# Decoder layer: three attention kinds, convolutional gated feed-forward, per-layer embedding gate

A Trainium2 kernel in Tile, and a series of changes to it. Each change is traced through the code, then its result is given.

The kernel runs one layer on 512 tokens of width 1024: `norm_tile` writes the gain-scaled, transposed input into `Th` and `Tl`, and eight head pairs of kinds A, B and C are projected by `in_pair` and attended by `attention`. Each fp32 operand of these projections is split into a high and a low part, and `mm3` sums three matmuls into a PSUM bank, while ScalarE, VectorE and GpSimd do the splits, biases and softmax. Weights stream through the tags `wraw`, `whi` and `wlo` of pool `pi`, which closes after the last input projection so that `w3` can use its bytes for `h` and the later weights; attention tiles live in pool `p1`, called `ap`. Output projection, a feed-forward part with a three-tap convolution, and a gated embedding follow. Semaphores come from the tracked reads and writes of each tile, and a tile waits for a free slot of its tag.

## The inputs

The reference program's inputs, by name, type and shape:

~~~text
x: float32 [1, 512, 1024]
p: float32 [1, 1, 512, 256]
ln_mix: float32 [1, 1024]
w_in: float32 [1, 1024, 3590]
qk_gain: float32 [1, 6, 64]
lam_params: float32 [1, 4, 64]
subln_gain: float32 [1, 64]
fgate_bias: float32 [1, 6]
rel_bias: float32 [1, 6, 257]
w_out: float32 [1, 1024, 1024]
ln_ffn: float32 [1, 1024]
w_up: float32 [1, 1024, 5632]
conv_w: float32 [1, 3, 5632]
conv_b: float32 [1, 5632]
w_down: float32 [1, 2816, 1024]
ln_ple: float32 [1, 1024]
w_ple_gate: float32 [1, 1024, 1024]
w_ple_proj: float32 [1, 256, 1024]
~~~

## The kernel

This version passes the check below.

~~~python
from contextlib import ExitStack
import concourse.bass as bass
import concourse.tile as tile
from concourse import mybir
from concourse.masks import make_identity
from concourse._compat import with_exitstack
F32 = mybir.dt.float32
F32R = mybir.dt.float32r
BF16 = mybir.dt.bfloat16
AF = mybir.ActivationFunctionType
ALU = mybir.AluOpType
AX = mybir.AxisListType
P = 128
D = 1024
S = 512
NT = S // P
KD = D // P
HD = 64
FF = 2816
NF = FF // P
PLE = 256
EPS = 1e-6
NEG = -1e30
CLIP = 128
NREL = 2 * CLIP + 1
LAM0 = 0.2
SLOPES = [2.0 ** (-8.0 * (h + 1) / 4) for h in range(4)]
IN_COLS = 3590
@with_exitstack
def kernel_body(ctx: ExitStack, tc: tile.TileContext, x, p, ln_mix, w_in, qk_gain,
                             lam_params, subln_gain, fgate_bias, rel_bias, w_out, ln_ffn, w_up,
                             conv_w, conv_b, w_down, ln_ple, w_ple_gate, w_ple_proj, out):
    nc = tc.nc
    x = x[0]
    p = p[0, 0]
    out = out[0]
    w_in, w_out, w_up, w_down = w_in[0], w_out[0], w_up[0], w_down[0]
    w_ple_gate, w_ple_proj = w_ple_gate[0], w_ple_proj[0]
    def f32(ap):
        return ap.bitcast(F32)
    cp = ctx.enter_context(tc.tile_pool(name="cp", bufs=1))
    dp = ctx.enter_context(tc.tile_pool(name="dp", bufs=1, space=bass.MemoryType.DRAM))
    ps = ctx.enter_context(tc.tile_pool(name="ps", bufs=1, space=bass.MemoryType.PSUM))
    def bank(tag, name):
        return ps.tile([P, 512], F32, tag=tag, bufs={"z": 2, "s": 2, "t": 3, "o": 1}[tag], name=name)
    Th = [cp.tile([P, 4, S], F32R, tag=f"Th{g}", name=f"Th{g}") for g in range(2)]
    Tl = [cp.tile([P, 4, S], F32R, tag=f"Tl{g}", name=f"Tl{g}") for g in range(2)]
    ident = cp.tile([P, P], F32, tag="ident", name="ident")
    make_identity(nc, ident)
    nhalf = cp.tile([P, 8], F32, tag="nhalf", name="nhalf")
    nc.vector.memset(nhalf, -0.5)
    onec = cp.tile([P, 1], F32, tag="onec", name="onec")
    nc.vector.memset(onec, 1.0)
    rstd = cp.tile([P, NT, 4], F32, tag="rstd", name="rstd")
    nc.scalar.preload_act_table_set("natural_log_exp_and_others")
    cols0 = cp.tile([P, 96], F32, tag="cols0", name="cols0")
    cols1 = cp.tile([P, 96], F32, tag="cols1", name="cols1")
    def load_gain(pool, tag, bufs, vec, name):
        g = pool.tile([P, D], F32, tag=tag, bufs=bufs, name=name)
        nc.sync.dma_start(out=g, in_=bass.AP(vec.tensor, vec.offset, [[0, P], [1, D]]))
        return g
    pi_cm = tc.tile_pool(name="pi", bufs=1)
    pi = pi_cm.__enter__()
    W = {"pool": pi, "n": 768, "raw": 4, "hi": 8, "lo": 8}
    def load_w(src_fn, nk, m, n, name):
        wp, we = W["pool"], W["n"]
        raw = wp.tile([P, we], F32, tag="wraw", bufs=W["raw"], name=f"{name}_r")
        for dst, src in src_fn(raw):
            nc.sync.dma_start(out=dst, in_=src)
        hi = wp.tile([P, we], F32R, tag="whi", bufs=W["hi"], name=f"{name}_h")
        lo = wp.tile([P, we], F32R, tag="wlo", bufs=W["lo"], name=f"{name}_l")
        hv, lv = (t[:, : nk * n].rearrange("p (k c) -> p k c", k=nk) for t in (hi, lo))
        rv = raw[:, : nk * m].rearrange("p (k c) -> p k c", k=nk)
        nc.scalar.copy(hv[:, :, :m], rv)
        nc.vector.tensor_tensor(out=lv[:, :, :m], in0=rv, in1=f32(hv[:, :, :m]), op=ALU.subtract)
        return hv, lv
    def load_rect(w, k0, nk, c0, ncol, name):
        rows = w[k0 * P : (k0 + nk) * P, c0 : c0 + ncol].rearrange("(k p) c -> p k c", p=P)
        return load_w(lambda raw: [(raw[:, : nk * ncol].rearrange("p (k c) -> p k c", k=nk), rows)],
                      nk, ncol, ncol, name)
    def mm3(acc, ah, al, bh, bl, first, last):
        nc.tensor.matmul(acc, ah, bh, start=first, stop=False)
        nc.tensor.matmul(acc, ah, bl, start=False, stop=False)
        nc.tensor.matmul(acc, al, bh, start=False, stop=last)
    def token_stats(t, src, junk):
        r = rstd[:, t, :]
        nc.scalar.activation(junk, src, AF.Square, accum_out=r[:, 0:1])
        nc.gpsimd.tensor_scalar(r[:, 1:2], r[:, 0:1], 1.0 / D, EPS, ALU.mult, ALU.add)
        nc.gpsimd.tensor_tensor(out=r[:, 2:3], in0=r[:, 1:2], in1=nhalf[:, 0:1], op=ALU.pow)
        nc.gpsimd.tensor_scalar(r[:, 3:4], r[:, 2:3], r[:, 2:3], 1.0 / HD, ALU.mult, ALU.mult)
    def norm_tile(t, src, gain, name, scaled, tmp):
        if scaled:
            token_stats(t, src, tmp(BF16, 2, f"{name}_sq{t}"))
        for g in range(2):
            hn = tmp(F32, 1, f"{name}_hn{t}_{g}")
            c = slice(g * S, (g + 1) * S)
            if scaled:
                nc.vector.scalar_tensor_tensor(hn, src[:, c], rstd[:, t, 2:3], gain[:, c], ALU.mult, ALU.mult)
            else:
                nc.vector.tensor_tensor(out=hn, in0=src[:, c], in1=gain[:, c], op=ALU.mult)
            pt = bank("t", f"{name}_t{t}_{g}")
            for k in range(4):
                nc.tensor.transpose(pt[:, k * P : (k + 1) * P], hn[:, k * P : (k + 1) * P], ident)
            v = pt.rearrange("p (k c) -> p k c", k=4)
            dh = Th[g][:, :, t * P : (t + 1) * P]
            dl = Tl[g][:, :, t * P : (t + 1) * P]
            nc.scalar.copy(dh, v)
            nc.vector.tensor_tensor(out=dl, in0=v, in1=f32(dh), op=ALU.subtract)
        if not scaled:
            token_stats(t, src, tmp(BF16, 2, f"{name}_sq{t}"))
    def tcol(T, k, t):
        return T[k // 4][:, k % 4, t * P : (t + 1) * P]
    p1 = tc.tile_pool(name="p1", bufs=1, side="right")
    ap = p1.__enter__()
    def in_w(c0, stride, ngrp, extra, name):
        n = ngrp * P + extra
        m = ngrp * P
        res = []
        for kk in range(KD // 2):
            def fn(raw):
                v = raw[:, : 2 * m].rearrange("p (k g c) -> p k g c", k=2, g=ngrp)
                return [(v[:, k], bass.AP(w_in.tensor, w_in.offset + (2 * kk + k) * P * IN_COLS + c0,
                                          [[IN_COLS, P], [stride, ngrp], [1, P]])) for k in range(2)]
            hi, lo = load_w(fn, 2, m, n, f"{name}_{kk}")
            if extra:
                src = wfg[:, 2 * kk : 2 * kk + 2, :]
                nc.scalar.copy(hi[:, :, m:n], src)
                nc.vector.tensor_tensor(out=lo[:, :, m:n], in0=src, in1=f32(hi[:, :, m:n]), op=ALU.subtract)
            res.append((hi, lo))
        return res, n
    def load_x(t):
        xt = ap.tile([P, D], F32, tag="o", bufs=4, name=f"x{t}")
        nc.sync.dma_start(out=xt, in_=x[t * P : (t + 1) * P, :])
        return xt
    xs = [load_x(0)]
    g_mix = load_gain(ap, "zn", 2, ln_mix[0], "g_mix")
    first_w = in_w(0, 512, 3, 0, "A0")
    for t in range(1, NT):
        xs.append(load_x(t))
    for t in range(NT):
        norm_tile(t, xs[t], g_mix, "n1", False,
                  lambda dt, m, n: ap.tile([P, S * m], dt, tag="opair", bufs=5, name=n))
    rows0 = ap.tile([P, P], F32, tag="e0", bufs=2, name="rows0")
    rows1 = ap.tile([P, P], F32, tag="e0", bufs=2, name="rows1")
    nc.gpsimd.memset(rows0, 0.0)
    nc.gpsimd.memset(rows1, 0.0)
    for j in range(2):
        nc.sync.dma_start(out=rows0[0:6, j * HD : (j + 1) * HD], in_=qk_gain[0])
        nc.sync.dma_start(out=rows0[6:7, j * HD : (j + 1) * HD], in_=subln_gain)
    nc.sync.dma_start(out=rows0[8:52, :], in_=conv_w[0, 0].rearrange("(f p) -> f p", p=P))
    nc.sync.dma_start(out=rows0[52:96, :], in_=conv_w[0, 1].rearrange("(f p) -> f p", p=P))
    nc.sync.dma_start(out=rows1[8:52, :], in_=conv_w[0, 2].rearrange("(f p) -> f p", p=P))
    nc.sync.dma_start(out=rows1[52:96, :], in_=conv_b[0].rearrange("(f p) -> f p", p=P))
    fgb = ap.tile([P, 6], F32, tag="fgb", name="fgb")
    nc.sync.dma_start(out=fgb, in_=bass.AP(fgate_bias.tensor, fgate_bias.offset, [[0, P], [1, 6]]))
    lam_t = ap.tile([P, 4, HD], F32, tag="e1", bufs=2, name="lam_t")
    nc.sync.dma_start(out=lam_t, in_=bass.AP(lam_params.tensor, lam_params.offset, [[0, P], [HD, 4], [1, HD]]))
    relt = ap.tile([6, NREL], F32, tag="relt", name="relt")
    nc.sync.dma_start(out=relt, in_=rel_bias[0])
    pc = bank("t", "pc")
    nc.tensor.transpose(pc[:, 0:P], rows0, ident)
    nc.tensor.transpose(pc[:, P : 2 * P], rows1, ident)
    nc.vector.tensor_copy(cols0, pc[:, 0:96])
    nc.vector.tensor_copy(cols1, pc[:, P : P + 96])
    gq = cp.tile([P, 8], F32, tag="gq", name="gq")
    nc.gpsimd.tensor_scalar(gq[:, 0:6], cols0[:, 0:6], HD ** -0.5, 1.0, ALU.mult, ALU.mult)
    nc.gpsimd.tensor_scalar(gq[:, 6:7], cols0[:, 6:7], 1.0 - LAM0, 1.0, ALU.mult, ALU.mult)
    lam_p = ap.tile([P, 2, HD], F32, tag="e0", bufs=2, name="lam_p")
    nc.vector.tensor_tensor(out=lam_p[:, 0, :], in0=lam_t[:, 0, :], in1=lam_t[:, 1, :], op=ALU.mult)
    nc.vector.tensor_tensor(out=lam_p[:, 1, :], in0=lam_t[:, 2, :], in1=lam_t[:, 3, :], op=ALU.mult)
    lam_s = ap.tile([P, 4], F32, tag="lams", name="lam_s")
    nc.vector.tensor_reduce(out=lam_s[:, 0:2], in_=lam_p, axis=AX.X, op=ALU.add)
    nc.scalar.activation(lam_s[:, 2:4], lam_s[:, 0:2], AF.Exp)
    nlam = ap.tile([P, 1], F32, tag="nlam", name="nlam")
    nc.vector.tensor_tensor(out=nlam, in0=lam_s[:, 3:4], in1=lam_s[:, 2:3], op=ALU.subtract)
    nc.gpsimd.tensor_scalar(nlam, nlam, -LAM0, 1.0, ALU.add, ALU.mult)
    EU = 640
    rel_x = dp.tile([6, P, 640], F32, tag="rel_x", name="rel_x")
    def rel_tables():
        ec = ap.tile([6, EU - NREL], F32, tag="e2", bufs=2, name="ec")
        nc.vector.memset(ec, 0.0)
        nc.vector.tensor_scalar(ec, ec, relt[:, NREL - 1 : NREL], 1.0, ALU.add, ALU.mult)
        er = ap.tile([6, NREL], F32, tag="e2", bufs=2, name="er")
        rev = bass.AP(relt.tensor, relt.offset + NREL - 1, [relt.ap[0], [-1, NREL]])
        nc.vector.tensor_copy(er, rev)
        rel_d = dp.tile([6, EU], F32, tag="rel_d", name="rel_d")
        nc.sync.dma_start(out=rel_d[:, : EU - NREL], in_=ec)
        nc.sync.dma_start(out=rel_d[:, EU - NREL :], in_=er)
        nc.sync.dma_start(out=rel_x, in_=bass.AP(rel_d.tensor, rel_d.offset, [[EU, 6], [0, P], [1, EU]]))
    dist = ap.tile([P, S], F32, tag="fbias", bufs=3, name="dist")
    nc.gpsimd.iota(dist, [[-1, S]], base=384, channel_multiplier=1, allow_small_or_imprecise_dtypes=True)
    nc.vector.scalar_tensor_tensor(dist, dist, -1.0, dist, ALU.mult, ALU.max)
    bones = ap.tile([P, P], F32, tag="bones", name="bones")
    nc.gpsimd.memset(bones, 0.0)
    nc.gpsimd.memset(bones[0:HD, 0:HD], 1.0)
    nc.gpsimd.memset(bones[HD:P, HD:P], 1.0)
    wfg = ap.tile([P, KD, 6], F32, tag="wfg", name="wfg")
    nc.sync.dma_start(out=wfg, in_=w_in[:, 2432:2438].rearrange("(k p) c -> p k c", p=P))
    fg = ap.tile([P, NT, P], F32, tag="fbias", bufs=3, name="fg")
    nc.vector.memset(fg, 0.0)
    def qk_zn(z, zn, t, name):
        sq = ap.tile([P, 2 * P], F32, tag="sq", bufs=1, name=f"{name}_sq{t}")
        nc.scalar.activation(sq, z[:, 0 : 2 * P], AF.Square)
        rs = ap.tile([P, 8], F32, tag="rs", bufs=3, name=f"{name}_rs{t}")
        nc.vector.tensor_reduce(out=rs[:, 0:4], in_=sq.rearrange("p (g c) -> p g c", c=HD), axis=AX.X, op=ALU.add)
        nc.gpsimd.tensor_scalar(rs[:, 0:4], rs[:, 0:4], rstd[:, t, 3:4], EPS, ALU.mult, ALU.add)
        nc.gpsimd.tensor_tensor(out=rs[:, 4:8], in0=rs[:, 0:4], in1=nhalf[:, 0:4], op=ALU.pow)
        nc.gpsimd.tensor_scalar(rs[:, 4:8], rs[:, 4:8], rstd[:, t, 2:3], 1.0, ALU.mult, ALU.mult)
        nc.vector.tensor_tensor(out=zn[:, t, :].rearrange("p (g c) -> p g c", c=HD),
                                in0=z[:, 0 : 2 * P].rearrange("p (g c) -> p g c", c=HD),
                                in1=rs[:, 4:8].unsqueeze(2).broadcast_to([P, 4, HD]), op=ALU.mult)
    def split_cols(zn, j, g, name):
        pt = bank("t", f"{name}_p")
        for t in range(NT):
            nc.tensor.transpose(pt[:, t * P : (t + 1) * P], zn[:, t, j * P : (j + 1) * P], ident)
        th = ap.tile([P, S], F32R, tag="qkh", bufs=6, name=f"{name}_h")
        tl = ap.tile([P, S], F32R, tag="qkl", bufs=6, name=f"{name}_l")
        nc.scalar.activation(th, pt, AF.Identity, scale=g)
        nc.vector.scalar_tensor_tensor(tl, pt, g, f32(th), ALU.mult, ALU.subtract)
        return th, tl
    def project(ws, n, t, acc):
        for k in range(KD):
            wh, wl = ws[k // 2]
            mm3(acc[:, :n], tcol(Th, k, t), tcol(Tl, k, t), wh[:, k % 2, :], wl[:, k % 2, :], k == 0, k == KD - 1)
    def in_pair(kind, i):
        name = f"{kind}{i}"
        if kind == "A":
            ws, n = first_w if i == 0 else in_w(i * P, 512, 3, 0, name)
        elif kind == "B":
            ws, n = in_w(1280 + i * P, 384, 3, 0, name)
        else:
            ws, n = in_w(2438 + i * P, 384, 3, 0, name)
        gi = {"A": 0, "B": 2, "C": 4}[kind]
        V = ap.tile([P, NT, 2 * P], F32R, tag="V", bufs=3, name=f"{name}_V")
        zn = ap.tile([P, NT, 2 * P], F32, tag="zn", bufs=2, name=f"{name}_zn")
        for t in range(NT):
            z = bank("z", f"{name}_z{t}")
            project(ws, n, t, z)
            vh = bass.AP(V.tensor, V[:, t, :].offset, [V.ap[0], [192, 2], [1, HD]])
            zv = z[:, 2 * P : 3 * P].rearrange("p (g c) -> p g c", c=HD)
            nc.scalar.activation(vh, zv, AF.Copy, scale=rstd[:, t, 2:3])
            nc.vector.scalar_tensor_tensor(V[:, t, HD : HD + P].rearrange("p (g c) -> p g c", c=HD), zv,
                                           rstd[:, t, 2:3], f32(vh), ALU.mult, ALU.subtract)
            qk_zn(z, zn, t, name)
        maps = [split_cols(zn, 0, gq[:, gi : gi + 1], f"{name}_q")
                + split_cols(zn, 1, cols0[:, gi + 1 : gi + 2], f"{name}_k")]
        if kind == "A":
            extra = 6 if i == 0 else 0
            ws, n = in_w(256 + i * P, 512, 2, extra, name + "b")
            zn = ap.tile([P, NT, 2 * P], F32, tag="zn", bufs=2, name=f"{name}_znb")
            for t in range(NT):
                z = bank("z", f"{name}_zb{t}")
                project(ws, n, t, z)
                if extra:
                    nc.vector.scalar_tensor_tensor(fg[:, t, 0:6], z[:, 2 * P : 2 * P + 6], rstd[:, t, 2:3], fgb,
                                                   ALU.mult, ALU.add)
                qk_zn(z, zn, t, name + "b")
            maps.append(split_cols(zn, 0, gq[:, 0:1], f"{name}_q2")
                        + split_cols(zn, 1, cols0[:, 1:2], f"{name}_k2"))
        return maps, V
    fk_d = dp.tile([6, S], F32, tag="fk_d", name="fk_d")
    fq = ap.tile([P, NT, 8], F32, tag="fq", name="fq")
    def forget_cumsum():
        xv = fg[:, :, 0:6]
        fa = ap.tile([P, NT, 6], F32, tag="fa", name="fa")
        nc.vector.scalar_tensor_tensor(fa, xv, -1.0, xv, ALU.mult, ALU.max)
        nc.scalar.activation(fa, fa, AF.Exp, scale=-1.0)
        nc.scalar.activation(fa, fa, AF.Ln, bias=onec)
        nc.vector.scalar_tensor_tensor(xv, xv, 0.0, fa, ALU.min, ALU.subtract)
        pf = bank("t", "pf")
        for t in range(NT):
            nc.tensor.transpose(pf[:, t * P : (t + 1) * P], fg[:, t, :], ident)
        fs = ap.tile([P, S], F32, tag="bias", bufs=3, name="fs")
        ones = ap.tile([P, S], F32, tag="bias", bufs=3, name="f_ones")
        nc.gpsimd.memset(ones, 1.0)
        nc.vector.tensor_tensor_scan(fs, ones, pf, 0.0, ALU.mult, ALU.add)
        nc.sync.dma_start(out=fk_d, in_=fs[0:6, :])
        pq = bank("t", "pq")
        for t in range(NT):
            nc.tensor.transpose(pq[:, t * P : (t + 1) * P], fs[:, t * P : (t + 1) * P], ident)
        nc.vector.tensor_copy(fq[:, :, 0:6], pq.rearrange("p (t c) -> p t c", t=NT)[:, :, 0:6])
    ptc = [[ap.tile([P, S], F32R, tag=f"ptc{a}{b}", name=f"ptc{a}{b}") for b in range(2)] for a in range(1)]
    for a in range(1):
        for b in range(2):
            nc.scalar.activation(ptc[a][b][:, 0:P], ident, AF.Copy, scale=0.0)
    head_no = [0]
    def head_bias(kind, hd):
        tb = ap.tile([P, S], F32, tag="bias", bufs=3, name=f"bias_{kind}{hd}")
        if kind == "A":
            nc.gpsimd.tensor_scalar(tb, dist, -SLOPES[hd], 1.0, ALU.mult, ALU.mult)
        elif kind == "C":
            src = bass.AP(rel_x.tensor, rel_x[hd].offset + P - 1, [[EU - 1, P], [1, S]])
            nc.sync.dma_start(out=tb, in_=src)
        else:
            nc.sync.dma_start(out=tb, in_=bass.AP(fk_d.tensor, fk_d[hd : hd + 1, :].offset, [[0, P], [1, S]]))
        if kind != "B":
            nc.gpsimd.memset(tb[0:HD, S - HD : S], NEG)
            return lambda qb: tb[:, S - (qb + 1) * P : S]
        def get(qb):
            L = (qb + 1) * P
            fb = ap.tile([P, S], F32, tag="fbias", bufs=3, name=f"fb_{hd}_{qb}")
            nc.gpsimd.tensor_scalar(fb[:, :L], tb[:, :L], -1.0, fq[:, qb, hd : hd + 1], ALU.mult, ALU.add)
            nc.gpsimd.affine_select(fb[:, qb * P : L], fb[:, qb * P : L], pattern=[[-1, P]],
                                    compare_op=ALU.is_ge, fill=NEG, base=0, channel_multiplier=1)
            return fb[:, :L]
        return get
    def softmax_map(m, base, qb, bias, name):
        L = (qb + 1) * P
        N = max(L, 256)
        qh, ql, kh, kl = (t[base : base + HD, :] for t in m)
        q0 = qb * P
        sp = bank("s", f"{name}_s")
        nc.tensor.matmul(sp[:, :N], qh[:, q0 : q0 + P], kh[:, :N], start=True, stop=False)
        nc.tensor.matmul(sp[:, :N], qh[:, q0 : q0 + P], kl[:, :N], start=False, stop=False)
        nc.tensor.matmul(sp[:, :N], ql[:, q0 : q0 + P], kh[:, :N], start=False, stop=True)
        e = ap.tile([P, L], F32, tag=f"e{qb}", bufs=2, name=f"{name}_e")
        st = ap.tile([P, 4], F32, tag="st", bufs=8, name=f"{name}_st")
        nc.vector.tensor_tensor_reduce(out=e, in0=sp[:, :L], in1=bias, scale=-1.0, scalar=3.0e38,
                                       op0=ALU.add, op1=ALU.min, accum_out=st[:, 0:1])
        nc.scalar.activation(e, e, AF.Exp, scale=-1.0, bias=st[:, 0:1], accum_out=st[:, 1:2])
        nc.vector.reciprocal(st[:, 2:3], st[:, 1:2])
        return e, st
    def attention(kind, i, maps, V):
        name = f"{kind}{i}"
        opair = ap.tile([P, S], F32, tag="opair", bufs=5, name=f"{name}_o")
        for hh in range(2):
            base = hh * HD
            hd = 2 * i + hh
            bias = head_bias(kind, hd)
            probs = []
            for qb in range(NT):
                L = (qb + 1) * P
                bq = bias(qb)
                e, st = softmax_map(maps[0], base, qb, bq, f"{name}_{hh}_{qb}")
                if kind == "A":
                    e2, st2 = softmax_map(maps[1], base, qb, bq, f"{name}_{hh}_{qb}b")
                    nc.gpsimd.tensor_scalar(e2, e2, st2[:, 2:3], nlam, ALU.mult, ALU.mult)
                    nc.vector.scalar_tensor_tensor(e, e, st[:, 2:3], e2, ALU.mult, ALU.add)
                else:
                    nc.gpsimd.tensor_scalar(e, e, st[:, 2:3], 1.0, ALU.mult, ALU.mult)
                probs.append(e)
            tiles = []
            cz = ptc[head_no[0] % len(ptc)]
            head_no[0] += 1
            for kb in range(2):
                n = (NT - kb) * P
                pt = bank("t", f"{name}_{hh}_pt{kb}")
                for qb in range(kb, NT):
                    nc.tensor.transpose(pt[:, (qb - kb) * P : (qb - kb + 1) * P], probs[qb][:, kb * P : (kb + 1) * P], ident)
                th = ap.tile([P, S], F32R, tag="pth", bufs=3, name=f"{name}_{hh}_pth{kb}")
                tl = ap.tile([P, S], F32R, tag="ptl", bufs=3, name=f"{name}_{hh}_ptl{kb}")
                nc.scalar.copy(th[:, :n], pt[:, :n])
                nc.vector.tensor_tensor(out=tl[:, :n], in0=pt[:, :n], in1=f32(th[:, :n]), op=ALU.subtract)
                tiles.append((th[:, :n], tl[:, :n]))
            pt = bank("t", f"{name}_{hh}_ptc")
            nc.tensor.transpose(pt[:, P : 2 * P], probs[3][:, 3 * P : 4 * P], ident)
            nc.tensor.transpose(pt[:, 2 * P : 3 * P], probs[2][:, 2 * P : 3 * P], ident)
            nc.tensor.transpose(pt[:, 3 * P : 4 * P], probs[3][:, 2 * P : 3 * P], ident)
            th, tl = cz
            nc.scalar.copy(th[:, P:], pt[:, P:])
            nc.vector.tensor_tensor(out=tl[:, P:], in0=pt[:, P:], in1=f32(th[:, P:]), op=ALU.subtract)
            tiles.append((th[:, 2 * P :], tl[:, 2 * P :]))
            tiles.append((th[:, : 2 * P], tl[:, : 2 * P]))
            po = bank("o", f"{name}_{hh}_po")
            for kb in range(NT):
                off = min(kb, 2) * P
                v = V[:, kb, hh * P : (hh + 1) * P]
                for j in range(2):
                    nc.tensor.matmul(po[:, off:], v, tiles[kb][j], start=kb == 0 and j == 0, stop=kb == 3 and j == 1)
            other = HD - base
            tmp = ap.tile([P, S], F32, tag="otmp", bufs=1, name=f"{name}_{hh}_ot")
            nc.scalar.copy(tmp[base : base + HD, :], po[other : other + HD, :])
            nc.vector.tensor_tensor(out=opair[base : base + HD, :], in0=po[base : base + HD, :],
                                    in1=tmp[base : base + HD, :], op=ALU.add)
        if kind == "A":
            sq = ap.tile([P, S], F32, tag="otmp", bufs=1, name=f"{name}_osq")
            nc.scalar.activation(sq, opair, AF.Square)
            pm = bank("o", f"{name}_pm")
            nc.tensor.matmul(pm, bones, sq, start=True, stop=True)
            mt = ap.tile([P, S], F32, tag="fbias", bufs=3, name=f"{name}_mt")
            nc.vector.tensor_scalar(mt, pm, 1.0 / HD, EPS, ALU.mult, ALU.add)
            y = ap.tile([P, S], F32, tag="fbias", bufs=3, name=f"{name}_y")
            nc.scalar.activation(y, mt, AF.Ln)
            nc.scalar.activation(y, y, AF.Exp, scale=-0.5)
            nc.vector.tensor_tensor(out=sq, in0=y, in1=y, op=ALU.mult)
            nc.vector.scalar_tensor_tensor(sq, sq, -0.5, mt, ALU.mult, ALU.mult)
            nc.vector.scalar_tensor_tensor(y, sq, 1.5, y, ALU.add, ALU.mult)
            nc.vector.scalar_tensor_tensor(opair, opair, gq[:, 6:7], y, ALU.mult, ALU.mult)
        return opair
    def split_o(k, opair):
        if k < 4:
            oh, ol = Th[0][:, k, :], Tl[0][:, k, :]
        else:
            o = ap.tile([P, 2, S], F32R, tag="o", bufs=4, name=f"o{k}")
            oh, ol = o[:, 0], o[:, 1]
        nc.scalar.copy(oh, opair)
        nc.vector.tensor_tensor(out=ol, in0=opair, in1=f32(oh), op=ALU.subtract)
        return oh, ol
    def out_proj(ks, oT, h):
        wts = {}
        for n in range(2):
            for k in range(ks[0], ks[-1], 2):
                hi, lo = load_rect(w_out, k, 2, n * S, S, f"wo{k}_{n}")
                wts[k], wts[k + 1] = (hi[:, 0], lo[:, 0]), (hi[:, 1], lo[:, 1])
            for t in range(NT):
                acc = bank("z", f"wo_{ks[0]}_{n}_{t}")
                for k in ks:
                    a, b = (o[:, t * P : (t + 1) * P] for o in oT[k])
                    mm3(acc, a, b, wts[k][0], wts[k][1], k == ks[0], k == ks[-1])
                hv = h[:, t, n * S : (n + 1) * S]
                nc.vector.tensor_tensor(out=hv, in0=hv, in1=acc, op=ALU.add)
    pairs = [("A", 0), ("A", 1), ("B", 0), ("B", 1), ("B", 2), ("C", 0), ("C", 1), ("C", 2)]
    oT = []
    cur = in_pair(*pairs[0])
    forget_cumsum()
    for n, pr in enumerate(pairs):
        o = attention(*pr, *cur)
        oT.append(o if n < 4 else split_o(n, o))
        if n + 1 < len(pairs):
            cur = in_pair(*pairs[n + 1])
        if n == 1:
            rel_tables()
        if n + 2 == len(pairs):
            pi_cm.__exit__(None, None, None)
            W.update(pool=ctx.enter_context(tc.tile_pool(name="w3", bufs=1, reuse_waits="tile")), n=1024, raw=3, hi=4, lo=4)
            h = W["pool"].tile([P, NT, D], F32, tag="h", name="h")
            for t in range(NT):
                nc.sync.dma_start(out=h[:, t, :], in_=x[t * P : (t + 1) * P, :])
    for k in range(4):
        oT[k] = split_o(k, oT[k])
    out_proj([0, 1, 2, 3], oT, h)
    out_proj([4, 5, 6, 7], oT, h)
    p1.__exit__(None, None, None)
    mp = ctx.enter_context(tc.tile_pool(name="mp", bufs=1, side="right", reuse_waits="tile"))
    def mtmp(dt, m, name):
        return mp.tile([P, S * m], dt, tag="conv", bufs=6, name=name)
    g_ffn = load_gain(mp, "gain", 1, ln_ffn[0], "g_ffn")
    for t in range(NT):
        norm_tile(t, h[:, t, :], g_ffn, "n2", True, mtmp)
    pproj = mp.tile([P, NT, D], F32, tag="pproj", name="pproj")
    def ple_proj():
        pT = []
        pin = mp.tile([P, NT, PLE], F32, tag="pin", name="pin")
        nc.sync.dma_start(out=pin, in_=p.rearrange("(t p) c -> p t c", p=P))
        for k in range(2):
            pt = bank("t", f"pT{k}")
            for t in range(NT):
                nc.tensor.transpose(pt[:, t * P : (t + 1) * P], pin[:, t, k * P : (k + 1) * P], ident)
            th = mp.tile([P, S], F32R, tag=f"pTh{k}", name=f"pTh{k}")
            tl = mp.tile([P, S], F32R, tag=f"pTl{k}", name=f"pTl{k}")
            nc.scalar.copy(th, pt)
            nc.vector.tensor_tensor(out=tl, in0=pt, in1=f32(th), op=ALU.subtract)
            pT.append((th, tl))
        for n in range(2):
            hi, lo = load_rect(w_ple_proj, 0, 2, n * S, S, f"wpp{n}")
            for t in range(NT):
                acc = bank("z", f"pp_{n}_{t}")
                for k in range(2):
                    a, b = (o[:, t * P : (t + 1) * P] for o in pT[k])
                    mm3(acc, a, b, hi[:, k], lo[:, k], k == 0, k == 1)
                nc.scalar.copy(pproj[:, t, n * S : (n + 1) * S], acc)
    def up_tile(f, halves):
        hi, lo = load_rect(w_up, 0, KD, f * P, P, f"wu{f}")
        u = bank("z" if f < NF else "s", f"u{f}")
        step = S // halves
        for a in range(halves):
            c = slice(a * step, (a + 1) * step)
            for k in range(KD):
                mm3(u[:, c], hi[:, k], lo[:, k], Th[k // 4][:, k % 4, c], Tl[k // 4][:, k % 4, c], k == 0, k == KD - 1)
        c = mp.tile([P, S], F32, tag="conv", bufs=6, name=f"c{f}")
        nc.scalar.activation(c, u, AF.Identity, scale=cols1[:, 8 + f : 9 + f], bias=cols1[:, 52 + f : 53 + f])
        nc.vector.scalar_tensor_tensor(c[:, 1:], u[:, : S - 1], cols0[:, 52 + f : 53 + f], c[:, 1:], ALU.mult, ALU.add)
        nc.vector.scalar_tensor_tensor(c[:, 2:], u[:, : S - 2], cols0[:, 8 + f : 9 + f], c[:, 2:], ALU.mult, ALU.add)
        return c
    def ff_tile(f, halves=1):
        cg = up_tile(f, halves)
        cv = up_tile(NF + f, halves)
        nc.scalar.activation(cg, cg, AF.Silu)
        nc.vector.tensor_tensor(out=cg, in0=cg, in1=cv, op=ALU.mult)
        gh = mp.tile([P, S], F32R, tag="gh", bufs=12, name=f"gh{f}")
        gl = mp.tile([P, S], F32R, tag="gl", bufs=12, name=f"gl{f}")
        nc.scalar.copy(gh, cg)
        nc.vector.tensor_tensor(out=gl, in0=cg, in1=f32(gh), op=ALU.subtract)
        return gh, gl
    def down(fs, gT):
        for n in range(2):
            accs = [bank("t" if t < 3 else "o", f"dn_{fs[0]}_{n}_{t}") for t in range(NT)]
            for f in fs:
                if (f - fs[0]) % 2 == 0:
                    hi, lo = load_rect(w_down, f, 2, n * S, S, f"wd{f}_{n}")
                j = (f - fs[0]) % 2
                for t in range(NT):
                    a, b = (g[:, t * P : (t + 1) * P] for g in gT[f])
                    mm3(accs[t], a, b, hi[:, j], lo[:, j], f == fs[0], f == fs[-1])
            for t in range(NT):
                hv = h[:, t, n * S : (n + 1) * S]
                nc.vector.tensor_tensor(out=hv, in0=hv, in1=accs[t], op=ALU.add)
    gT = {}
    for f in range(12):
        gT[f] = ff_tile(f, 2 if f < 1 else 1)
        if f == 2:
            ple_proj()
    down(list(range(12)), gT)
    for f in range(12, NF):
        gT[f] = ff_tile(f)
    down(list(range(12, NF)), gT)
    g_ple = load_gain(mp, "gain", 1, ln_ple[0], "g_ple")
    for t in range(NT):
        norm_tile(t, h[:, t, :], g_ple, "n3", False, mtmp)
    for n in range(2):
        ws = []
        for k in range(0, KD, 2):
            hi, lo = load_rect(w_ple_gate, k, 2, n * S, S, f"wg{k}_{n}")
            ws += [(hi[:, 0], lo[:, 0]), (hi[:, 1], lo[:, 1])]
        for t in range(NT):
            acc = bank("z", f"pg_{n}_{t}")
            for k in range(KD):
                mm3(acc, tcol(Th, k, t), tcol(Tl, k, t), ws[k][0], ws[k][1], k == 0, k == KD - 1)
            y = mp.tile([P, S], F32, tag="conv", bufs=6, name=f"y{n}_{t}")
            c = slice(n * S, (n + 1) * S)
            nc.scalar.activation(y, acc, AF.Sigmoid, scale=rstd[:, t, 2:3])
            nc.vector.tensor_tensor(out=y, in0=y, in1=pproj[:, t, c], op=ALU.mult)
            nc.vector.tensor_tensor(out=y, in0=y, in1=h[:, t, c], op=ALU.add)
            nc.sync.dma_start(out=out[t * P : (t + 1) * P, c], in_=y)
_INS = ['x', 'p', 'ln_mix', 'w_in', 'qk_gain', 'lam_params', 'subln_gain', 'fgate_bias', 'rel_bias',
        'w_out', 'ln_ffn', 'w_up', 'conv_w', 'conv_b', 'w_down', 'ln_ple', 'w_ple_gate', 'w_ple_proj']
_OUTS = [((1, 512, 1024), 'float32')]
def kernel(**inputs):
    import numpy as _np
    import concourse.bacc as _bacc
    import concourse.tile as _tile
    from concourse import mybir as _mybir
    from concourse.bass_utils import run_bass_kernel_spmd as _run
    nc = _bacc.Bacc("TRN2", target_bir_lowering=False, num_devices=1)
    arrays, args = {}, []
    for name in _INS:
        a = _np.ascontiguousarray(inputs[name])
        arrays[f"in_{name}_dram"] = a
        args.append(nc.dram_tensor(f"in_{name}_dram", a.shape, _mybir.dt.from_np(a.dtype), kind="ExternalInput").ap())
    for i, (shape, dtype) in enumerate(_OUTS):
        dt = _mybir.dt.from_np(_np.dtype(dtype))
        args.append(nc.dram_tensor(f"out_{i}_dram", shape, dt, kind="ExternalOutput").ap())
    with _tile.TileContext(nc, schedule_with_timeline_sim=True) as tc:
        kernel_body(tc, *args)
    r = _run(nc, [arrays], core_ids=[0])
    got = tuple(r.results[0][f"out_{i}_dram"] for i in range(len(_OUTS)))
    return got[0]
~~~

## The check

Each version is built for the chip and then run in the instruction-level simulator with its race detector on. The run must end, and the outputs must be finite and agree with the reference within bounds. A version can fail by a data race (a PSUM bank conflict among them), a semaphore race, a deadlock, NaN or inf, wrong values, a read of memory that it has not written, or a refusal by the build. The simulator fills memory that was never written with NaN and refuses most reads of bytes that still belong to an earlier tile. Tile gives a tile its slot at its first write; tiles of one tag take their slots in the order in which the code first writes them, while other ready work may be reordered; a deadlock over slots is found when the kernel is built.

## Change 1, to the kernel above

~~~diff
--- before.py
+++ after.py
@@ -232,7 +232,7 @@
             ws, n = in_w(2438 + i * P, 384, 3, 0, name)
         gi = {"A": 0, "B": 2, "C": 4}[kind]
         V = ap.tile([P, NT, 2 * P], F32R, tag="V", bufs=3, name=f"{name}_V")
-        zn = ap.tile([P, NT, 2 * P], F32, tag="zn", bufs=2, name=f"{name}_zn")
+        zn = pi.tile([P, NT, 2 * P], F32, tag="zn", bufs=2, name=f"{name}_zn")
         for t in range(NT):
             z = bank("z", f"{name}_z{t}")
             project(ws, n, t, z)
~~~

The first `zn` tile of each `in_pair` call is now taken from pool `pi` instead of `ap`, while `g_mix` and the second `zn` of the A pairs stay in `ap`. Two things are to be checked: whether the transposes in `split_cols` finish reading `zn` before `w3` tiles take over `pi`'s bytes, and whether `cp`, `pi` and `ap` together fit in an SBUF partition.

`zn` is read by the transposes in `split_cols`, which `in_pair` calls. `pi_cm.__exit__(None, None, None)` stands under `n + 2 == len(pairs)`, that is n = 6, after `cur = in_pair(*pairs[n + 1])` has traced the last pair, C2. A slot's release depends on every access of its tile, and `w3` opens after the exit, so any of its tiles that lies on `zn`'s bytes waits for those transposes. The first place holds.

Per partition, `cp` has four 8 KiB tiles in `Th` and `Tl` plus 1.4 KiB of small tiles, 33.4 KiB. `pi` had 4 + 8 + 8 slots of 768 floats, 60 KiB. A `zn` slot is 4 · 256 floats, 4 KiB, so two of them make `pi` 68 KiB.

In `ap`, `g_mix` and the `_znb` tiles keep tag `zn` at 8 KiB. With `qkh` and `qkl` 24, `o` 16, `V` 12, `pth` and `ptl` 12, `opair` 10 and 31.4 for the rest, `ap` needs 113.4 KiB. All three pools are open together: 214.8 KiB. The Trainium skill's SBUF page leaves about 208 KiB, so `p1` cannot be placed and the build refuses the kernel.

Verdict: the build refuses it.

Result: the version was refused by the build.

~~~text
ValueError: Not enough space for pool "p1" with 113.375 kb per partition, max_allocated=0 in MemoryType.SB. There was 106.4375 kb per partition left
  Pool allocated at kernel.py:114
  line 544, in kernel: kernel_body(tc, *args)
~~~

## Change 2, to the kernel above

~~~diff
--- before.py
+++ after.py
@@ -155,7 +155,7 @@
     nc.sync.dma_start(out=fgb, in_=bass.AP(fgate_bias.tensor, fgate_bias.offset, [[0, P], [1, 6]]))
     lam_t = ap.tile([P, 4, HD], F32, tag="e1", bufs=2, name="lam_t")
     nc.sync.dma_start(out=lam_t, in_=bass.AP(lam_params.tensor, lam_params.offset, [[0, P], [HD, 4], [1, HD]]))
-    relt = ap.tile([6, NREL], F32, tag="relt", name="relt")
+    relt = ap.tile([6, NREL], F32, tag="e1", bufs=2, name="relt")
     nc.sync.dma_start(out=relt, in_=rel_bias[0])
     pc = bank("t", "pc")
     nc.tensor.transpose(pc[:, 0:P], rows0, ident)
~~~

The tile `relt` loses its own tag and shares the two slots of tag `e1` with `lam_t` and the `qb` 1 score tiles. Two things are to be checked: whether `relt`'s last readers, in `rel_tables`, can run without waiting on `e1` tiles that need its slot, and whether `e1` slots sized for 257 floats still fit in `ap`.

Tag `e1` is first written in the order `lam_t`, `relt`, then the qb 1 score tiles. `lam_t` is free once `lam_p` is formed. `relt` is held until `nc.vector.tensor_copy(er, rev)` in `rel_tables`, called at `n == 1` after both A attentions. `ec` and `er` carry tag `e2`, so they are first written after the A pairs' qb 2 score tiles.

In head 0 of A0 at qb 1, the first map's `e` takes `lam_t`'s slot. The second map's tile then finds two of two slots held. That `e` is released only after `scalar_tensor_tensor(e, e, st[:, 2:3], e2, ...)`, which needs the second map's tile. `relt` must wait for `er`, behind the qb 2 tiles. The qb 2 `tensor_tensor_reduce` also first-writes an `st` tile, and tag `st` puts the blocked reduce's `st` before it. So qb 2 waits for qb 1, qb 1 for `relt`, and `relt` for qb 2.

An `e1` slot grows from 1,024 to 1,056 bytes, 64 bytes over both, while the 1,056 bytes of tag `relt` go, so `ap` fits. The kernel deadlocks over slots.

Verdict: it deadlocks.

Result: the version deadlocked.

~~~text
DeadlockException: Deadlock detected!
Tile bias_A3_1377 (needed by I-1378, InstTensorScalarPtr from kernel.py::290) is waiting for a slot of tag 'bias' of pool 'p1' (bufs=3); all of that tag's slots are held by bias_A0_642, bias_A1_760, bias_A2_1259.
Tile A0_0_1b_e_678 (needed by I-680, InstCustomDveAnt from kernel.py::318) is waiting for a slot of tag 'e1' of pool 'p1' (bufs=2); all of that tag's slots are held by A0_0_1_e_669, relt_232.
Tile A0_0_2b_s_694 (needed by I-695, InstMatmult from kernel.py::313) is waiting for a slot of tag 's' of pool 'ps' (bufs=2); all of that tag's slots are held by A0_0_1b_s_674, A0_0_2_s_685.
[cut]
~~~

## Change 3, to the kernel above

~~~diff
--- before.py
+++ after.py
@@ -247,7 +247,7 @@
         if kind == "A":
             extra = 6 if i == 0 else 0
             ws, n = in_w(256 + i * P, 512, 2, extra, name + "b")
-            zn = ap.tile([P, NT, 2 * P], F32, tag="zn", bufs=2, name=f"{name}_znb")
+            zn = pi.tile([P, NT, 2 * P], F32, tag="zn", bufs=2, name=f"{name}_znb")
             for t in range(NT):
                 z = bank("z", f"{name}_zb{t}")
                 project(ws, n, t, z)
@@ -418,8 +418,6 @@
         oT.append(o if n < 4 else split_o(n, o))
         if n + 1 < len(pairs):
             cur = in_pair(*pairs[n + 1])
-        if n == 1:
-            rel_tables()
         if n + 2 == len(pairs):
             pi_cm.__exit__(None, None, None)
             W.update(pool=ctx.enter_context(tc.tile_pool(name="w3", bufs=1, reuse_waits="tile")), n=1024, raw=3, hi=4, lo=4)
~~~

The second `zn` tile of the A pairs moves from pool `ap` to `pi`, and the call to `rel_tables` after the second pair is removed. Two things are to be checked: whether a `zn` tag in both `pi` and `ap` fits in an SBUF partition, and whether `rel_x` is written before `head_bias` reads it for the C heads.

Per partition, `cp` takes 33.4 KiB, of which `Th` and `Tl` are 32. `pi` takes 4 + 8 + 8 weight slots of 3 KiB, 60 KiB. The moved tile is `[P, NT, 2 * P]`, 1,024 floats or 4 KiB, and `bufs=2` lifts `pi` to 68 KiB. In `ap`, `g_mix` and the first `zn` of every pair still use tag `zn`, so its two 4 KiB slots remain. `ec` and `er` do not set the size of tag `e2`, because the qb 2 score tile has 384 floats, so `ap` stays at 113.4 KiB.

The three pools are open at the same time and need 33.4 + 68 + 113.4 = 214.8 KiB. The Trainium skill's SBUF page gives about 208 KiB per partition after the descriptor scratch. `p1`, opened after the other two, does not fit.

`rel_x` is written only by the last DMA inside `rel_tables`, and the loop now leaves that body unentered, while `head_bias` for kind `"C"` reads `rel_x`. That is a second fault, a read of unwritten DRAM, but it needs a run. Placing the pools comes first, and the build refuses there.

Verdict: the build refuses it.

Result: the version was refused by the build.

~~~text
ValueError: Not enough space for pool "p1" with 113.375 kb per partition, max_allocated=0 in MemoryType.SB. There was 106.4375 kb per partition left
  Pool allocated at kernel.py:114
  line 542, in kernel: kernel_body(tc, *args)
~~~

## Change 4, to the kernel above

~~~diff
--- before.py
+++ after.py
@@ -118,9 +118,9 @@
         res = []
         for kk in range(KD // 2):
             def fn(raw):
-                v = raw[:, : 2 * m].rearrange("p (k g c) -> p k g c", k=2, g=ngrp)
-                return [(v[:, k], bass.AP(w_in.tensor, w_in.offset + (2 * kk + k) * P * IN_COLS + c0,
-                                          [[IN_COLS, P], [stride, ngrp], [1, P]])) for k in range(2)]
+                src = bass.AP(w_in.tensor, w_in.offset + 2 * kk * P * IN_COLS + c0,
+                              [[IN_COLS, P], [P * IN_COLS, 2], [stride, ngrp], [1, P]])
+                return [(raw[:, : 2 * m].rearrange("p (k g c) -> p k g c", k=2, g=ngrp), src)]
             hi, lo = load_w(fn, 2, m, n, f"{name}_{kk}")
             if extra:
                 src = wfg[:, 2 * kk : 2 * kk + 2, :]
@@ -155,7 +155,7 @@
     nc.sync.dma_start(out=fgb, in_=bass.AP(fgate_bias.tensor, fgate_bias.offset, [[0, P], [1, 6]]))
     lam_t = ap.tile([P, 4, HD], F32, tag="e1", bufs=2, name="lam_t")
     nc.sync.dma_start(out=lam_t, in_=bass.AP(lam_params.tensor, lam_params.offset, [[0, P], [HD, 4], [1, HD]]))
-    relt = ap.tile([6, NREL], F32, tag="relt", name="relt")
+    relt = ap.tile([6, NREL], F32, tag="e1", bufs=2, name="relt")
     nc.sync.dma_start(out=relt, in_=rel_bias[0])
     pc = bank("t", "pc")
     nc.tensor.transpose(pc[:, 0:P], rows0, ident)
~~~

Each `in_w` block is loaded by one DMA over both row groups instead of two, and `relt` moves into the two slots of tag `e1`. Two things are to be checked: whether the merged source pattern visits elements in the order of the `raw` view, and whether `relt`'s slot can be released to the `e1` score tiles that follow it.

The merged source reaches element (p, k, g, c) at `2 * kk * P * IN_COLS + c0` + p · `IN_COLS` + k · `P * IN_COLS` + g · `stride` + c. The two former DMAs put k into the offset as `(2 * kk + k) * P * IN_COLS`, the same address. The destination view `"p (k g c) -> p k g c"` walks k, g, c in that order, and the row-group step lies on the DRAM side. The first place holds.

Tag `e1` has two slots and the order `lam_t`, `relt`, qb 1 score tiles. After `lam_p` is formed, A0's first qb 1 tile `e` takes `lam_t`'s slot. The second map's tile needs another; the holders are `e` and `relt`. `e` waits for `scalar_tensor_tensor(e, e, st[:, 2:3], e2, ...)`, whose input is that second tile.

`relt` waits for `nc.vector.tensor_copy(er, rev)`, called at `n == 1`. `er` has tag `e2`, behind A0's qb 2 score tiles. The reduce writing those also first-writes an `st` tile, which tag order puts after the `st` of the stuck qb 1 reduce. The stuck reduce thus waits for `relt`, `relt` for `er`, and `er` for the stuck reduce: a deadlock at build.

Verdict: it deadlocks.

Result: the version deadlocked.

~~~text
DeadlockException: Deadlock detected!
Tile bias_A3_1361 (needed by I-1362, InstTensorScalarPtr from kernel.py::290) is waiting for a slot of tag 'bias' of pool 'p1' (bufs=3); all of that tag's slots are held by bias_A0_634, bias_A1_752, bias_A2_1243.
Tile A0_0_1b_e_670 (needed by I-672, InstCustomDveAnt from kernel.py::318) is waiting for a slot of tag 'e1' of pool 'p1' (bufs=2); all of that tag's slots are held by A0_0_1_e_661, relt_228.
Tile A0_0_2b_s_686 (needed by I-687, InstMatmult from kernel.py::313) is waiting for a slot of tag 's' of pool 'ps' (bufs=2); all of that tag's slots are held by A0_0_1b_s_666, A0_0_2_s_677.
[cut]
~~~

## Change 5, to the kernel above

~~~diff
--- before.py
+++ after.py
@@ -61,23 +61,24 @@
         return g
     pi_cm = tc.tile_pool(name="pi", bufs=1)
     pi = pi_cm.__enter__()
-    W = {"pool": pi, "n": 768, "raw": 4, "hi": 8, "lo": 8}
-    def load_w(src_fn, nk, m, n, name):
+    W = {"pool": pi, "n": 768, "raw": 3, "hi": 7, "lo": 7}
+    def load_w(src_fn, n, name):
         wp, we = W["pool"], W["n"]
         raw = wp.tile([P, we], F32, tag="wraw", bufs=W["raw"], name=f"{name}_r")
         for dst, src in src_fn(raw):
             nc.sync.dma_start(out=dst, in_=src)
         hi = wp.tile([P, we], F32R, tag="whi", bufs=W["hi"], name=f"{name}_h")
         lo = wp.tile([P, we], F32R, tag="wlo", bufs=W["lo"], name=f"{name}_l")
-        hv, lv = (t[:, : nk * n].rearrange("p (k c) -> p k c", k=nk) for t in (hi, lo))
-        rv = raw[:, : nk * m].rearrange("p (k c) -> p k c", k=nk)
-        nc.scalar.copy(hv[:, :, :m], rv)
-        nc.vector.tensor_tensor(out=lv[:, :, :m], in0=rv, in1=f32(hv[:, :, :m]), op=ALU.subtract)
-        return hv, lv
+        nc.scalar.copy(hi[:, :n], raw[:, :n])
+        nc.vector.tensor_tensor(out=lo[:, :n], in0=raw[:, :n], in1=f32(hi[:, :n]), op=ALU.subtract)
+        return hi, lo
     def load_rect(w, k0, nk, c0, ncol, name):
         rows = w[k0 * P : (k0 + nk) * P, c0 : c0 + ncol].rearrange("(k p) c -> p k c", p=P)
-        return load_w(lambda raw: [(raw[:, : nk * ncol].rearrange("p (k c) -> p k c", k=nk), rows)],
-                      nk, ncol, ncol, name)
+        def fn(raw):
+            return [(raw[:, : nk * ncol].rearrange("p (k c) -> p k c", k=nk), rows)]
+        hi, lo = load_w(fn, nk * ncol, name)
+        v = lambda t: t[:, : nk * ncol].rearrange("p (k c) -> p k c", k=nk)
+        return v(hi), v(lo)
     def mm3(acc, ah, al, bh, bl, first, last):
         nc.tensor.matmul(acc, ah, bh, start=first, stop=False)
         nc.tensor.matmul(acc, ah, bl, start=False, stop=False)
@@ -114,19 +115,23 @@
     ap = p1.__enter__()
     def in_w(c0, stride, ngrp, extra, name):
         n = ngrp * P + extra
-        m = ngrp * P
         res = []
         for kk in range(KD // 2):
             def fn(raw):
-                v = raw[:, : 2 * m].rearrange("p (k g c) -> p k g c", k=2, g=ngrp)
-                return [(v[:, k], bass.AP(w_in.tensor, w_in.offset + (2 * kk + k) * P * IN_COLS + c0,
-                                          [[IN_COLS, P], [stride, ngrp], [1, P]])) for k in range(2)]
-            hi, lo = load_w(fn, 2, m, n, f"{name}_{kk}")
-            if extra:
-                src = wfg[:, 2 * kk : 2 * kk + 2, :]
-                nc.scalar.copy(hi[:, :, m:n], src)
-                nc.vector.tensor_tensor(out=lo[:, :, m:n], in0=src, in1=f32(hi[:, :, m:n]), op=ALU.subtract)
-            res.append((hi, lo))
+                v = raw[:, : 2 * n].rearrange("p (k c) -> p k c", k=2)
+                o = []
+                for k in range(2):
+                    src = bass.AP(w_in.tensor, w_in.offset + (2 * kk + k) * P * IN_COLS + c0,
+                                  [[IN_COLS, P], [stride, ngrp], [1, P]])
+                    o.append((v[:, k, 0 : ngrp * P].rearrange("p (g c) -> p g c", g=ngrp), src))
+                if extra:
+                    src = bass.AP(w_in.tensor, w_in.offset + 2 * kk * P * IN_COLS + 2432,
+                                  [[IN_COLS, P], [P * IN_COLS, 2], [1, 6]])
+                    o.append((v[:, :, ngrp * P : n], src))
+                return o
+            hi, lo = load_w(fn, 2 * n, f"{name}_{kk}")
+            v = lambda t: t[:, : 2 * n].rearrange("p (k c) -> p k c", k=2)
+            res.append((v(hi), v(lo)))
         return res, n
     def load_x(t):
         xt = ap.tile([P, D], F32, tag="o", bufs=4, name=f"x{t}")
@@ -155,7 +160,7 @@
     nc.sync.dma_start(out=fgb, in_=bass.AP(fgate_bias.tensor, fgate_bias.offset, [[0, P], [1, 6]]))
     lam_t = ap.tile([P, 4, HD], F32, tag="e1", bufs=2, name="lam_t")
     nc.sync.dma_start(out=lam_t, in_=bass.AP(lam_params.tensor, lam_params.offset, [[0, P], [HD, 4], [1, HD]]))
-    relt = ap.tile([6, NREL], F32, tag="relt", name="relt")
+    relt = ap.tile([6, NREL], F32, tag="e1", bufs=2, name="relt")
     nc.sync.dma_start(out=relt, in_=rel_bias[0])
     pc = bank("t", "pc")
     nc.tensor.transpose(pc[:, 0:P], rows0, ident)
@@ -175,18 +180,17 @@
     nc.vector.tensor_tensor(out=nlam, in0=lam_s[:, 3:4], in1=lam_s[:, 2:3], op=ALU.subtract)
     nc.gpsimd.tensor_scalar(nlam, nlam, -LAM0, 1.0, ALU.add, ALU.mult)
     EU = 640
-    rel_x = dp.tile([6, P, 640], F32, tag="rel_x", name="rel_x")
-    def rel_tables():
-        ec = ap.tile([6, EU - NREL], F32, tag="e2", bufs=2, name="ec")
-        nc.vector.memset(ec, 0.0)
-        nc.vector.tensor_scalar(ec, ec, relt[:, NREL - 1 : NREL], 1.0, ALU.add, ALU.mult)
-        er = ap.tile([6, NREL], F32, tag="e2", bufs=2, name="er")
-        rev = bass.AP(relt.tensor, relt.offset + NREL - 1, [relt.ap[0], [-1, NREL]])
-        nc.vector.tensor_copy(er, rev)
-        rel_d = dp.tile([6, EU], F32, tag="rel_d", name="rel_d")
-        nc.sync.dma_start(out=rel_d[:, : EU - NREL], in_=ec)
-        nc.sync.dma_start(out=rel_d[:, EU - NREL :], in_=er)
-        nc.sync.dma_start(out=rel_x, in_=bass.AP(rel_d.tensor, rel_d.offset, [[EU, 6], [0, P], [1, EU]]))
+    ec = ap.tile([6, EU - NREL], F32, tag="e2", bufs=2, name="ec")
+    nc.vector.memset(ec, 0.0)
+    nc.vector.tensor_scalar(ec, ec, relt[:, NREL - 1 : NREL], 1.0, ALU.add, ALU.mult)
+    er = ap.tile([6, NREL], F32, tag="e2", bufs=2, name="er")
+    rev = bass.AP(relt.tensor, relt.offset + NREL - 1, [relt.ap[0], [-1, NREL]])
+    nc.vector.tensor_copy(er, rev)
+    rel_d = dp.tile([6, EU], F32, tag="rel_d", name="rel_d")
+    nc.sync.dma_start(out=rel_d[:, : EU - NREL], in_=ec)
+    nc.sync.dma_start(out=rel_d[:, EU - NREL :], in_=er)
+    rel_x = dp.tile([6, P, EU], F32, tag="rel_x", name="rel_x")
+    nc.sync.dma_start(out=rel_x, in_=bass.AP(rel_d.tensor, rel_d.offset, [[EU, 6], [0, P], [1, EU]]))
     dist = ap.tile([P, S], F32, tag="fbias", bufs=3, name="dist")
     nc.gpsimd.iota(dist, [[-1, S]], base=384, channel_multiplier=1, allow_small_or_imprecise_dtypes=True)
     nc.vector.scalar_tensor_tensor(dist, dist, -1.0, dist, ALU.mult, ALU.max)
@@ -418,8 +422,6 @@
         oT.append(o if n < 4 else split_o(n, o))
         if n + 1 < len(pairs):
             cur = in_pair(*pairs[n + 1])
-        if n == 1:
-            rel_tables()
         if n + 2 == len(pairs):
             pi_cm.__exit__(None, None, None)
             W.update(pool=ctx.enter_context(tc.tile_pool(name="w3", bufs=1, reuse_waits="tile")), n=1024, raw=3, hi=4, lo=4)
~~~

Forget-gate columns now load through `raw` in `in_w`, the weight tags lose one slot each, `relt` joins tag `e1`, and the `rel_x` tables are built before the first projection. Two things are to be checked: whether `raw`'s first `2 * n` columns are all written in the layout `project` reads, and whether `relt`'s readers finish without needing later `e1` tiles.

With `ngrp` 3, n is 384 and two DMAs fill columns 0–383 and 384–767 of `raw`. With `extra` 6 and `ngrp` 2, n is 262: the group DMAs fill 0–255 and 262–517, and the third fills 256–261 and 518–523 from columns 2432–2437 of the same rows. `load_w` copies exactly `2 * n` columns, 524 here, all written. The view `"p (k c) -> p k c"` puts block k at 262·k, so `project` reads the gate columns into z columns 256–261, where `fg` takes them. One `in_w` needs four `whi` and four `wlo` tiles live, within seven; a `raw` tile is freed after its copy and subtract, so three suffice.

`ec` and `er` are now the first two tiles of tag `e2`, which has two empty slots. `memset`, `tensor_scalar` and `tensor_copy(er, rev)` need only those slots and `relt`'s DMA, so `relt` is released with no score tile involved, and the `e1` tiles follow. The DMAs through `rel_d` then write `rel_x`, and the tracked write orders the C heads' reads after it. Both places hold.

Verdict: it passes the check.

Result: the version passed the check.

## Change 6, on top of change 5

~~~diff
--- before.py
+++ after.py
@@ -138,7 +138,7 @@
         nc.sync.dma_start(out=xt, in_=x[t * P : (t + 1) * P, :])
         return xt
     xs = [load_x(0)]
-    g_mix = load_gain(ap, "zn", 2, ln_mix[0], "g_mix")
+    g_mix = load_gain(pi, "zn", 2, ln_mix[0], "g_mix")
     first_w = in_w(0, 512, 3, 0, "A0")
     for t in range(1, NT):
         xs.append(load_x(t))
@@ -180,17 +180,18 @@
     nc.vector.tensor_tensor(out=nlam, in0=lam_s[:, 3:4], in1=lam_s[:, 2:3], op=ALU.subtract)
     nc.gpsimd.tensor_scalar(nlam, nlam, -LAM0, 1.0, ALU.add, ALU.mult)
     EU = 640
-    ec = ap.tile([6, EU - NREL], F32, tag="e2", bufs=2, name="ec")
-    nc.vector.memset(ec, 0.0)
-    nc.vector.tensor_scalar(ec, ec, relt[:, NREL - 1 : NREL], 1.0, ALU.add, ALU.mult)
-    er = ap.tile([6, NREL], F32, tag="e2", bufs=2, name="er")
-    rev = bass.AP(relt.tensor, relt.offset + NREL - 1, [relt.ap[0], [-1, NREL]])
-    nc.vector.tensor_copy(er, rev)
-    rel_d = dp.tile([6, EU], F32, tag="rel_d", name="rel_d")
-    nc.sync.dma_start(out=rel_d[:, : EU - NREL], in_=ec)
-    nc.sync.dma_start(out=rel_d[:, EU - NREL :], in_=er)
-    rel_x = dp.tile([6, P, EU], F32, tag="rel_x", name="rel_x")
-    nc.sync.dma_start(out=rel_x, in_=bass.AP(rel_d.tensor, rel_d.offset, [[EU, 6], [0, P], [1, EU]]))
+    rel_x = dp.tile([6, P, 640], F32, tag="rel_x", name="rel_x")
+    def rel_tables():
+        ec = ap.tile([6, EU - NREL], F32, tag="e2", bufs=2, name="ec")
+        nc.vector.memset(ec, 0.0)
+        nc.vector.tensor_scalar(ec, ec, relt[:, NREL - 1 : NREL], 1.0, ALU.add, ALU.mult)
+        er = ap.tile([6, NREL], F32, tag="e2", bufs=2, name="er")
+        rev = bass.AP(relt.tensor, relt.offset + NREL - 1, [relt.ap[0], [-1, NREL]])
+        nc.vector.tensor_copy(er, rev)
+        rel_d = dp.tile([6, EU], F32, tag="rel_d", name="rel_d")
+        nc.sync.dma_start(out=rel_d[:, : EU - NREL], in_=ec)
+        nc.sync.dma_start(out=rel_d[:, EU - NREL :], in_=er)
+        nc.sync.dma_start(out=rel_x, in_=bass.AP(rel_d.tensor, rel_d.offset, [[EU, 6], [0, P], [1, EU]]))
     dist = ap.tile([P, S], F32, tag="fbias", bufs=3, name="dist")
     nc.gpsimd.iota(dist, [[-1, S]], base=384, channel_multiplier=1, allow_small_or_imprecise_dtypes=True)
     nc.vector.scalar_tensor_tensor(dist, dist, -1.0, dist, ALU.mult, ALU.max)
@@ -203,7 +204,7 @@
     fg = ap.tile([P, NT, P], F32, tag="fbias", bufs=3, name="fg")
     nc.vector.memset(fg, 0.0)
     def qk_zn(z, zn, t, name):
-        sq = ap.tile([P, 2 * P], F32, tag="sq", bufs=1, name=f"{name}_sq{t}")
+        sq = pi.tile([P, 2 * P], F32, tag="sq", bufs=1, name=f"{name}_sq{t}")
         nc.scalar.activation(sq, z[:, 0 : 2 * P], AF.Square)
         rs = ap.tile([P, 8], F32, tag="rs", bufs=3, name=f"{name}_rs{t}")
         nc.vector.tensor_reduce(out=rs[:, 0:4], in_=sq.rearrange("p (g c) -> p g c", c=HD), axis=AX.X, op=ALU.add)
@@ -236,7 +237,7 @@
             ws, n = in_w(2438 + i * P, 384, 3, 0, name)
         gi = {"A": 0, "B": 2, "C": 4}[kind]
         V = ap.tile([P, NT, 2 * P], F32R, tag="V", bufs=3, name=f"{name}_V")
-        zn = ap.tile([P, NT, 2 * P], F32, tag="zn", bufs=2, name=f"{name}_zn")
+        zn = pi.tile([P, NT, 2 * P], F32, tag="zn", bufs=2, name=f"{name}_zn")
         for t in range(NT):
             z = bank("z", f"{name}_z{t}")
             project(ws, n, t, z)
@@ -251,7 +252,7 @@
         if kind == "A":
             extra = 6 if i == 0 else 0
             ws, n = in_w(256 + i * P, 512, 2, extra, name + "b")
-            zn = ap.tile([P, NT, 2 * P], F32, tag="zn", bufs=2, name=f"{name}_znb")
+            zn = pi.tile([P, NT, 2 * P], F32, tag="zn", bufs=2, name=f"{name}_znb")
             for t in range(NT):
                 z = bank("z", f"{name}_zb{t}")
                 project(ws, n, t, z)
~~~

Tiles `g_mix`, `sq` and both `zn` move from pool `ap` to `pi`, and the inline building of `rel_x` is wrapped in a function `rel_tables`. Two things are to be checked: whether every read of `zn` and `sq` ends before `w3` tiles reuse `pi`'s bytes, and whether `rel_x` is written before `head_bias` reads it for the C heads.

`sq` is last read by the `tensor_reduce` in `qk_zn`, and `zn` by the transposes in `split_cols`. At n = 6 the call `cur = in_pair(*pairs[n + 1])` traces the last of these, for C2, and `pi_cm.__exit__` follows it. Releases depend on every access of a tile, so `w3` tiles wait for those reads. `pi` grows from 51 to 60 KiB by two 4 KiB `zn` slots and one 1 KiB `sq` slot, `w3` also takes 60, and `ap` loses the same 9 KiB. The first place holds.

`rel_x` is a DRAM tile whose writer is `nc.sync.dma_start(out=rel_x, ...)`, now inside `rel_tables`. The version it starts from had dropped the call under `if n == 1:`, because the building stood inline. The loop goes from `cur = in_pair(*pairs[n + 1])` straight to `if n + 2 == len(pairs):`, so that body is defined and not entered.

`head_bias` for kind `"C"` copies 128 · 512 elements of `rel_x` into `tb` for hd 0. Every one is unwritten, hence NaN in the simulator.

Verdict: it produces NaN or inf.

Result: the version produced NaN or inf.

~~~text
NonfiniteError: rel_x_251 has 65536 nan elements, 100%
~~~

## Change 7, to the kernel above

~~~diff
--- before.py
+++ after.py
@@ -203,12 +203,11 @@
         nc.scalar.activation(sq, z[:, 0 : 2 * P], AF.Square)
         rs = ap.tile([P, 8], F32, tag="rs", bufs=3, name=f"{name}_rs{t}")
         nc.vector.tensor_reduce(out=rs[:, 0:4], in_=sq.rearrange("p (g c) -> p g c", c=HD), axis=AX.X, op=ALU.add)
-        nc.gpsimd.tensor_scalar(rs[:, 0:4], rs[:, 0:4], rstd[:, t, 3:4], EPS, ALU.mult, ALU.add)
+        nc.vector.tensor_scalar(rs[:, 0:4], rs[:, 0:4], rstd[:, t, 3:4], EPS, ALU.mult, ALU.add)
         nc.gpsimd.tensor_tensor(out=rs[:, 4:8], in0=rs[:, 0:4], in1=nhalf[:, 0:4], op=ALU.pow)
-        nc.gpsimd.tensor_scalar(rs[:, 4:8], rs[:, 4:8], rstd[:, t, 2:3], 1.0, ALU.mult, ALU.mult)
-        nc.vector.tensor_tensor(out=zn[:, t, :].rearrange("p (g c) -> p g c", c=HD),
-                                in0=z[:, 0 : 2 * P].rearrange("p (g c) -> p g c", c=HD),
-                                in1=rs[:, 4:8].unsqueeze(2).broadcast_to([P, 4, HD]), op=ALU.mult)
+        nc.vector.scalar_tensor_tensor(zn[:, t, :].rearrange("p (g c) -> p g c", c=HD),
+                                       z[:, 0 : 2 * P].rearrange("p (g c) -> p g c", c=HD), rstd[:, t, 2:3],
+                                       rs[:, 4:8].unsqueeze(2).broadcast_to([P, 4, HD]), ALU.mult, ALU.mult)
     def split_cols(zn, j, g, name):
         pt = bank("t", f"{name}_p")
         for t in range(NT):
@@ -274,7 +273,9 @@
         ones = ap.tile([P, S], F32, tag="bias", bufs=3, name="f_ones")
         nc.gpsimd.memset(ones, 1.0)
         nc.vector.tensor_tensor_scan(fs, ones, pf, 0.0, ALU.mult, ALU.add)
-        nc.sync.dma_start(out=fk_d, in_=fs[0:6, :])
+        nf = ap.tile([6, S], F32, tag="bias", bufs=3, name="nf")
+        nc.vector.tensor_scalar(nf, fs[0:6, :], -1.0, 1.0, ALU.mult, ALU.mult)
+        nc.sync.dma_start(out=fk_d, in_=nf)
         pq = bank("t", "pq")
         for t in range(NT):
             nc.tensor.transpose(pq[:, t * P : (t + 1) * P], fs[:, t * P : (t + 1) * P], ident)
~~~

In `qk_zn` one scaling moves to the vector engine and another is folded into the `zn` write, and `forget_cumsum` stores the negated sums `nf` in `fk_d`. Two things are to be checked: whether `zn` still equals `z` times both the `pow` result and `rstd`, and whether `get` in `head_bias` still forms `fq` minus the key's sum from `fk_d`.

Column 3 of `rstd` holds r²/64 and column 2 holds r. The vector `tensor_scalar` forms the sum of squares times r²/64 plus `EPS`, the same expression as on GpSimd. `pow` leaves its result in `rs[:, 4:8]`, and `scalar_tensor_tensor` computes (z · r) · `rs`, equal to z · (`rs` · r). Only z comes from PSUM, and tracked accesses order the engines. The first place holds.

In `forget_cumsum`, `fs` holds the running sums F of the log-sigmoid gates. `nf` is −F and takes the third of three `bias` slots beside `fs` and `ones`, so nothing blocks. `fk_d` now stores −F, while the transposes into `pq` still read `fs`, so `fq` is +F.

For kind `"B"`, `tb` is loaded from `fk_d`, and `get` computes `tb` · `-1.0` + `fq[:, qb, hd : hd + 1]`. With `tb` = −F of the key this is F of the query plus F of the key, where the difference was meant. The two differ by 2F of the key, which changes along the row, so the softmax does not cancel it. All six B heads get wrong weights, and wrong values reach the output.

Verdict: it gives wrong values.

Result: the version gave wrong values.

~~~text
output 0 (1, 512, 1024): relative error 2.410e-01 (under 2e-2 is asked for); farthest at (0, 293, 192): 3.2544806003570557 for -0.5763561725616455
~~~
